# A change to a kernel

A Trainium2 kernel in Tile. Each change is traced through the code before it is run; then its result is given, and at the end why.

## The inputs

From the reference program:

~~~python
D_MODEL = 1024
BATCH = 1
SEQ = 1024
DEPTH = 2
N_MIXERS = 3
EXPAND = 2
D_INNER = EXPAND * D_MODEL
GLA_HEADS = 4
GLA_DK = D_MODEL // GLA_HEADS
GLA_DV = D_INNER // GLA_HEADS
GLA_RANK = 16
GLA_GATE_NORM = 16.0
GLA_CHUNK = 64
DSA_HEADS = 16
DSA_HEAD_DIM = D_INNER // DSA_HEADS
IDX_HEADS = 8
IDX_DIM = 64
TOPK_MAX = 256
Q_BLOCK = 128
ATTN_SCALE = DSA_HEAD_DIM ** -0.5
INDEX_SCALE = (IDX_HEADS ** -0.5) * (IDX_DIM ** -0.5)
CONV_WIDTH = 31
ROPE_THETA = 500000.0
DSA_ROT_DIM = DSA_HEAD_DIM // 4
IDX_ROT_DIM = IDX_DIM // 4
PLE_DIM = 256
ALPHA = (2 * DEPTH) ** 0.25
BETA = (8 * DEPTH) ** -0.25
NORM_EPS = 1e-5
GLA_IN = 2 * GLA_HEADS * GLA_DK + 2 * D_INNER + GLA_RANK
DSA_IN = 2 * D_INNER + 2 * DSA_HEAD_DIM + IDX_HEADS * IDX_DIM + IDX_DIM + IDX_HEADS
CONV_IN = 3 * D_INNER
kernel_name = 'hybrid_gla_dsa_conformer_deepnorm'
_drawn_inputs = setup_inputs
def setup_inputs(seed: int = 0) -> dict:
    key = jax.random.key(seed)
    ks = jax.random.split(key, 24)
    n_gla = len(range(0, DEPTH, N_MIXERS))
    n_dsa = len(range(1, DEPTH, N_MIXERS))
    n_conv = len(range(2, DEPTH, N_MIXERS))
    def normal(k, shape, scale):
        return jax.random.normal(k, shape, jnp.float32) * scale
    x = normal(ks[0], (BATCH, SEQ, D_MODEL), 1.0)
    p = normal(ks[1], (DEPTH, BATCH, SEQ, PLE_DIM), 1.0)
    offsets = jax.random.randint(ks[2], (BATCH, 1), 0, 1024, dtype=jnp.int32)
    positions = offsets + jnp.arange(SEQ, dtype=jnp.int32)[None, :]
    return {
        'x': x,
        'p': p,
        'positions': positions,
        'gla_w_in': normal(ks[3], (n_gla, D_MODEL, GLA_IN), D_MODEL ** -0.5),
        'gla_w_a2': normal(ks[4], (n_gla, GLA_RANK, GLA_HEADS * GLA_DK), GLA_RANK ** -0.5),
        'gla_b_a': normal(ks[5], (n_gla, GLA_HEADS * GLA_DK), 0.1),
        'gla_gn_g': 1.0 + normal(ks[6], (n_gla, D_INNER), 0.02),
        'gla_w_out': normal(ks[7], (n_gla, D_INNER, D_MODEL), BETA * D_INNER ** -0.5),
        'dsa_w_in': normal(ks[8], (n_dsa, D_MODEL, DSA_IN), D_MODEL ** -0.5),
        'dsa_w_out': normal(ks[9], (n_dsa, D_INNER, D_MODEL), BETA * D_INNER ** -0.5),
        'conv_w_in': normal(ks[10], (n_conv, D_MODEL, CONV_IN), D_MODEL ** -0.5),
        'conv_dw_w': normal(ks[11], (n_conv, CONV_WIDTH, D_INNER), CONV_WIDTH ** -0.5),
        'conv_dw_b': normal(ks[12], (n_conv, D_INNER), 0.02),
        'conv_ln_g': 1.0 + normal(ks[13], (n_conv, D_INNER), 0.02),
        'conv_ln_b': normal(ks[14], (n_conv, D_INNER), 0.02),
        'conv_w_out': normal(ks[15], (n_conv, D_INNER, D_MODEL), BETA * D_INNER ** -0.5),
        'ln_g': 1.0 + normal(ks[16], (DEPTH, D_MODEL), 0.02),
        'ln_b': normal(ks[17], (DEPTH, D_MODEL), 0.02),
        'ple_w': normal(ks[18], (DEPTH, PLE_DIM, D_MODEL), 0.5 * PLE_DIM ** -0.5),
        'ple_gate_w': normal(ks[19], (DEPTH, D_MODEL, D_MODEL), D_MODEL ** -0.5),
    }
def setup_inputs(seed=0):
    import zlib
    import numpy as np
    out = dict(_drawn_inputs(seed))
    spreads = {}
    factors = {'gla_w_a2': 2.724, 'gla_b_a': 6.041, 'gla_gn_g': 8.0}
    for name, (base, spread) in spreads.items():
        noise = np.random.default_rng([zlib.crc32(name.encode()), seed]).standard_normal(out[name].shape)
        drawn = base * np.exp(spread * noise) if base else spread * noise
        out[name] = __import__('jax').numpy.asarray(drawn.astype(out[name].dtype))
    for name, factor in factors.items():
        out[name] = (out[name] * factor).astype(out[name].dtype)
    return out
~~~

## The kernel

This version passes the check below. Parts that the changes do not touch are left out, as marked.

~~~python
import heapq
import math
from contextlib import ExitStack
import concourse.bass as bass
import concourse.tile as tile
from concourse import mybir
from concourse._compat import with_exitstack
F32 = mybir.dt.float32
F32R = mybir.dt.float32r
BF16 = mybir.dt.bfloat16
F16 = mybir.dt.float16
I32 = mybir.dt.int32
U8 = mybir.dt.uint8
AF = mybir.ActivationFunctionType
OP = mybir.AluOpType
PSUM = bass.MemoryType.PSUM
D = 1024
L = 1024
NH = 2
HT = 512
NK = 8
GH = 4
ALPHA = 4.0 ** 0.25
EPS = 1e-5
# ... lines 25 to 36 left out
IDX_FREQ = HEAD_FREQ[0::2]
class NotReady(Exception):
    pass
class Flow:
    def __init__(self, nc):
        self.pe = nc.tensor
        self.now, self.n, self.heap, self.pacers = 0.0, 0, [], []
    def mm(self, out, lhsT, rhs, start, stop):
        n = out.shape[-1] if len(out.shape) == 2 else math.prod(out.shape[1:])
        slow = lhsT.dtype == F32 or n < 256
        self.pe.matmul(out, lhsT, rhs, start=start, stop=stop)
        self.now += n * (4 if slow else 1) / 2400.0
    def transpose(self, out, in_, ident):
        self.pe.transpose(out, in_, ident)
        self.now += 0.109
    def at(self, t, fn):
        heapq.heappush(self.heap, (t, self.n, fn))
        self.n += 1
    def after(self, dt, fn):
        self.at(self.now + dt, fn)
    def chain(self, *steps):
        (_, first), rest = steps[0], steps[1:]
        first()
        if rest:
            self.after(rest[0][0], lambda: self.chain((0, rest[0][1]), *rest[1:]))
    def req(self, *have):
        if not all(have):
            raise NotReady
    def ordered(self, steps):
        count = [0]
        def wrap(i, f):
            def g():
                self.req(count[0] == i)
                f()
                count[0] += 1
            return g
        return [wrap(i, f) for i, f in enumerate(steps)]
    def one(self, late):
        t, _, fn = heapq.heappop(self.heap)
        try:
            fn()
            return True
        except NotReady:
            late.append((max(t, self.now) + 0.3, fn))
            return False
    def put_back(self, late):
        for t, fn in late:
            self.at(t, fn)
    def pace(self):
        late = []
        while self.heap and self.heap[0][0] <= self.now:
# ... lines 88 to 91 left out
    def need(self, have):
        late = []
        while not have():
            if self.one(late):
                self.put_back(late)
                late = []
        self.put_back(late)
    def drain(self):
        late = []
        while self.heap:
            if self.one(late):
                self.put_back(late)
                late = []
        assert not late
    def run(self, *gens):
        for g in gens:
            for _ in g:
                self.pace()
class Weights:
# ... lines 111 to 113 left out
        self.due = 0.0
        self.staged, self.parts = {}, {}
# ... lines 116 to 118 left out
    def step(self):
        if self.ns >= min(self.nu + 2, len(self.seq)):
            return False
        n, i = self.ns, self.part
        if i == 0:
            self.loads(n + 1)
            self.parts[n] = tuple(self.pool.tile([128, 1024], F32R, tag=t, name=t, bufs=4) for t in ("whi", "wlo"))
        st = self.staged[n]
        hi, lo = self.parts[n]
        c = slice((i % 2) * 512, (i % 2) * 512 + 512)
        if i < 2:
            self.nc.scalar.activation(hi[:, c], st[:, c], AF.Copy)
        else:
            self.nc.vector.tensor_sub(lo[:, c], st[:, c], hi[:, c].bitcast(F32))
        self.part = (i + 1) % 4
        if i == 3:
            self.staged.pop(n)
            self.ns += 1
            self.loads(self.ns + 2)
        return True
    def loads(self, upto):
        while self.nd < min(upto, len(self.seq)):
            st = self.pool.tile([128, 1024], F32, tag="wst", name="wst", bufs=2)
            self.nc.sync.dma_start(st, self.seq[self.nd][1])
            self.staged[self.nd] = st
            self.nd += 1
# ... lines 145 to 150 left out
class Background:
    def __init__(self):
        self.gen, self.gap, self.due = None, 0.0, 0.0
    def set(self, gen, gap):
        self.gen, self.gap = gen, gap
# ... lines 156 to 159 left out
    def step(self):
        try:
            next(self.gen)
        except StopIteration:
            self.gen = None
# ... lines 165 to 168 left out
def trunk_kernel(ctx, tc, x_tok, x_T, p_T, pos, freq, g_q, g_k, g_v, g_z, g_a, g_a2, g_ba, g_gn, g_o,
# ... lines 170 to 172 left out
    fl = Flow(nc)
    mm, after, chain = fl.mm, fl.after, fl.chain
    cp = ctx.enter_context(tc.tile_pool(name="cp", bufs=1))
    wp = ctx.enter_context(tc.tile_pool(name="wp", bufs=1))
    xp = ctx.enter_context(tc.tile_pool(name="xp", bufs=1))
    dp = ctx.enter_context(tc.tile_pool(name="dp", bufs=1, space=bass.MemoryType.DRAM))
    ctx.enter_context(tc.manual_schedule())
    def open_pool(stack, name, **kw):
        return stack.enter_context(tc.tile_pool(name=name, bufs=1, reuse_waits="tile", **kw))
# ... lines 182 to 195 left out
    for half in range(NH):
# ... lines 197 to 213 left out
    def last_outs(half):
        return [((6, 7), ch) for ch in range(2)] if half == 0 else [((7,), ch) for ch in range(2)]
    def do_keys(outs):
        return [(("do", j, ch), d_o[j // 2, ch, j % 2]) for js, ch in outs for j in js]
    dq = lambda h: (("dq", h), d_q[h])
    dz = lambda h: (("dz", h), d_z[h])
    for half in range(NH):
# ... lines 221 to 229 left out
    W = Weights(nc, wp, seq)
    bg = Background()
    fl.pacers += [W.pace, bg.pace]
    negs = cp.tile([128, 128], F32, name="negs")
    iota = negs.bitcast(I32)
    pool.iota(iota, pattern=[[1, 128]], base=0, channel_multiplier=-1)
    ident = cp.tile([128, 128], F32, name="ident")
    dve.tensor_scalar(ident, iota, 0.0, None, op0=OP.is_equal)
    cmask = cp.tile([128, 128], U8, name="cmask")
    dve.tensor_scalar(cmask, iota, 0.0, None, op0=OP.is_ge)
    fmask = cp.tile([128, 128], U8, name="fmask")
    dve.tensor_scalar(fmask, iota, 0.0, None, op0=OP.is_gt)
    pool.memset(negs, NEG)
    zeros = cp.tile([128, 128], F32, name="zeros")
    pool.memset(zeros, 0.0)
    mhalf = cp.tile([128, 4], F32, name="mhalf")
    dve.memset(mhalf, -0.5)
    kflip = cp.tile([128, 8], F32, name="kflip")
    pool.iota(kflip, pattern=[[128, 8]], base=-254, channel_multiplier=1, allow_small_or_imprecise_dtypes=True)
    ba = cp.tile([128, 8], F32, name="ba")
    gn = cp.tile([128, 16], F32, name="gn")
    lngb = cp.tile([128, 2, 2, 8], F32, name="lngb")
    fq = cp.tile([128, 4], F32, name="fq")
# ... lines 253 to 262 left out
    bias_t = {T: cp.tile([128, 128 * T + 128], BF16, name=f"bias{T}") for T in range(4)}
    x2s = dp.tile([NK, 128, L], F32, name="x2s")
    rope_s = dp.tile([4, 128, L], F32, name="rope_s")
    kv_s = dp.tile([6, 128, HT], F32, name="kv_s")
# ... lines 267 to 270 left out
    def lo_part(lo, src, hi):
        dve.tensor_sub(lo, src, hi.bitcast(F32))
    def split(hi, lo, src, done=None):
        def second():
            lo_part(lo, src, hi)
            if done:
                done()
        chain((0, lambda: act.activation(hi, src, AF.Copy)), (0.9, second))
    def x_tile():
        return xp.tile([128, HT], F32R, tag="x", name="x", bufs=18)
    class XT:
        def __init__(self):
            self.t = [None] * NK
        def put(self, k, src, alloc=None):
# ... lines 285 to 292 left out
        st = xp.tile([128, HT], F32, tag="xst", name="xst", bufs=2)
# ... lines 294 to 297 left out
        ps = pbank()
# ... lines 299 to 310 left out
        st = wp.tile([128, NK, 16], F32, tag="wsm", name="wsm")
# ... lines 312 to 320 left out
        ps = pbank()
# ... lines 322 to 388 left out
    def v_phase(u, X):
        h = u["h"]
        banks = [pbank(), pbank()] + [pp.tile([128, 512], F32, tag="U", name="U", bufs=2) for _ in range(2)]
        for c in range(4):
            hi, lo = W.take(("v", h, c))
            for t in range(4):
# ... lines 395 to 403 left out
                if c == 3:
                    vh, vl = t2k("v", F32R), t2k("v", F32R)
# ... lines 406 to 442 left out
    def core_steps(u):
        h, half = u["h"], u["half"]
# ... lines 445 to 447 left out
        u["ss"] = lp.tile([128, 4], F32, tag="ss", name="ss", bufs=2)
        u["rs"] = lp.tile([128, 4], F32, tag="rs", name="rs", bufs=2)
        st = {}
# ... lines 451 to 454 left out
        def make_S(c):
            parts = [[lp.tile([128, 512], F32R, tag=f"S{n}{d}", name="S") for n in "hl"] for d in range(2)]
            def high(d):
                return lambda: act.activation(parts[d][0], R[h][:, d], AF.Copy, scale=Dt[:, d, c:c + 1])
            def low(d):
                def f():
                    dve.scalar_tensor_tensor(parts[d][1], R[h][:, d], Dt[:, d, c:c + 1], parts[d][0].bitcast(F32),
                                             op0=OP.mult, op1=OP.subtract)
                    if d:
                        st["S", c] = parts
                        st["made", c] = True
                return f
            chain((0, high(0)), (0.6, high(1)), (0.5, low(0)), (0.6, low(1)))
        def s1(c):
            def f():
                cs = slice(c * 128, c * 128 + 128)
                if c == 0 and half:
                    make_S(0)
                tr = pp.tile([128, 3, 128], F32, tag="tr", name="tr")
                for d in range(2):
                    mm(tr[:, 0], k[:, d, cs], q[:, d, cs], d == 0, d == 1)
                if makes_state(c):
                    for d in range(2):
                        fl.transpose(tr[:, 1 + d], k[:, d, cs], ident)
                Af = Afs[c % 2]
                Ah = lp.tile([128, 128], F32R, tag="Ah", name="Ah", bufs=2)
                Al = lp.tile([128, 128], F32R, tag="Al", name="Al", bufs=2)
                kh = lp.tile([128, 2, 128], F32R, tag="kh", name="kh")
                kl = lp.tile([128, 2, 128], F32R, tag="kl", name="kl")
                def a():
                    dve.copy_predicated(Af, cmask, tr[:, 0])
                    if makes_state(c):
                        act.activation(kh, tr[:, 1:3], AF.Copy)
                def b():
                    if makes_state(c):
                        lo_part(kl, tr[:, 1:3], kh)
                        st["kt", c] = kh, kl
                    act.activation(Ah, Af, AF.Copy)
                def d_():
                    lo_part(Al, Af, Ah)
                    st["A", c] = Ah, Al
                chain((0, a), (0.6, b), (0.7, d_))
            return f
        def s2(c):
            def f():
                if not makes_state(c):
                    return
                fl.req(("kt", c) in st, v[c] is not None, not has_state(c) or ("made", c) in st)
                kh, kl = st.pop(("kt", c))
                vh, vl = v[c]
                for d in range(2):
                    ps = pp.tile([128, 512], F32, tag="U", name="U", bufs=2)
                    mm(ps, kh[:, d], vh, True, False)
                    mm(ps, kh[:, d], vl, False, False)
                    mm(ps, kl[:, d], vh, False, True)
                    if has_state(c):
                        dve.scalar_tensor_tensor(R[h][:, d], R[h][:, d], Dt[:, d, c:c + 1], ps,
# ... lines 512 to 519 stand in the diff
                cs = slice(c * 128, c * 128 + 128)
                fl.req(("A", c) in st, v[c] is not None, not has_state(c) or ("S", c) in st)
                Ah, Al = st.pop(("A", c))
                vh, vl = v[c]
                ps = pp.tile([128, 512], F32, tag="o", name="o")
                ops = [(Ah, vh), (Al, vh), (Ah, vl)]
                if has_state(c):
                    for d, (sh, sl) in enumerate(st.pop(("S", c))):
                        ops += [(qh[:, d, cs], sh), (ql[:, d, cs], sh), (qh[:, d, cs], sl)]
                for i, (l, r) in enumerate(ops):
                    mm(ps, l, r, i == 0, i == len(ops) - 1)
                ot = lp.tile([128, 512], F32, tag="ot", name="ot", bufs=2)
                dve.tensor_copy(ot, ps)
# ... lines 533 to 543 stand in the diff
                    fl.transpose(ps[:, b], ot[:, b * 128:b * 128 + 128], ident)
                uf = lp.tile([128, 4, 128], F32, tag="uf", name="uf", bufs=2)
                uh, ul = t2k("u", F32R), t2k("u", F32R)
                def done():
                    u["u"][c] = uh, ul
                    if c == 3:
                        pool.tensor_scalar(u["rs"], u["ss"], 1.0 / 512.0, EPS, op0=OP.mult, op1=OP.add)
                        pool.tensor_tensor(u["rs"], u["rs"], mhalf, op=OP.pow)
# ... lines 552 to 559 stand in the diff
            ps = pbank()
            n = 0
            for b in range(nb):
                uh, ul = U(t, b)
                hi, lo = parts[b // 2]
                ws = slice((b % 2) * 512, (b % 2) * 512 + 512)
                for l, r in ((uh, hi), (uh, lo), (ul, hi)):
                    mm(ps, l, r[:, ws], n == 0, n == 3 * nb - 1)
                    n += 1
                if b < nb - 1:
                    yield
            ys = y[:, t, ch * 512:ch * 512 + 512]
            if rs is not None:
                dve.scalar_tensor_tensor(ys, ps, rs[:, t:t + 1], ys, op0=OP.mult, op1=OP.add)
            else:
                dve.tensor_add(ys, ps, ys)
            if norm is not None:
                norm(t)
            yield
    def out_phase(u, y, norm=None):
        def U(t, b):
            fl.need(lambda: u["u"][t] is not None)
# ... lines 582 to 588 stand in the diff
            st = xp.tile([128, HT], F32, tag="xst", name="xst", bufs=2)
            nc.sync.dma_start(st, p_T[layer, k, :, half * HT:half * HT + HT])
            ph, pl = alloc(), alloc()
            after(3.0, lambda ph=ph, pl=pl, st=st: split(ph, pl, st))
            P.append((ph, pl))
        return P
    def norm_steps(y, np_):
# ... lines 596 to 599 left out
        def norm(t):
            def power():
                pool.tensor_scalar(rstd[:, t:t + 1], mv[:, t, 1:2], EPS, 1.0, op0=OP.add, op1=OP.mult)
                pool.tensor_tensor(rstd[:, t:t + 1], rstd[:, t:t + 1], mhalf[:, :1], op=OP.pow)
# ... lines 604 to 608 left out
            def apply():
                dve.tensor_scalar(y[:, t], y[:, t], mv[:, t, 0:1], rstd[:, t:t + 1],
                                  op0=OP.subtract, op1=OP.mult)
                f_done[t] = True
            chain((0, stats), (2.0, apply))
        return norm, f_done
    def tail(layer, Pt, y, y_done, final, tp, xps, x_alloc, tmp, turned=None):
        ple = [tp.tile([128, 4, HT], F32, tag="z", name="ple", bufs=2) for _ in range(2)]
        X1 = [None] * NK
        X = XT()
        def xpose(k):
            fl.need(lambda: all(y_done))
            ps = xps()
            for t in range(4):
                fl.transpose(ps[:, t * 128:t * 128 + 128], y[:, t, k * 128:k * 128 + 128], ident)
            X1[k] = tp.tile([128, HT], F32, tag="v", name="x1", bufs=8)
# ... lines 625 to 627 left out
        for c in range(2):
            hi, lo = W.take(("p", layer, c))
            for b in range(4):
                ps = pbank()
                n = 0
                for k in range(2):
                    ph, pl = Pt[k]
                    bs = slice(k * 512 + b * 128, k * 512 + b * 128 + 128)
                    for l, r in ((hi, ph), (hi, pl), (lo, ph)):
                        mm(ps, l[:, bs], r, n == 0, n == 5)
                        n += 1
                    if k == 0:
                        yield
                dve.tensor_copy(ple[c][:, b], ps)
                yield
                if c == 1:
                    xpose(2 * b)
                    yield
                    xpose(2 * b + 1)
                    yield
        if turned is not None:
            turned.append(True)
        for b in range(NK):
            def ev(ps, b=b):
                sg = tmp()
                def gated():
                    dve.tensor_mul(sg, sg, ple[b // 4][:, b % 4])
# ... lines 655 to 657 left out
            yield from fm_block(("t", layer, b), X, ev)
    def rope_tables():
        pi, pf, r, kk = (t.rearrange("p d t -> p (d t)") for t in R)
        s = pi
        nc.sync.dma_start(pi.bitcast(I32), bass.AP(tensor=pos.tensor, offset=pos.offset, ap=[[0, 128], [1, L]]))
        yield
        yield
        dve.tensor_copy(pf, pi.bitcast(I32))
        for i in range(2):
            dve.tensor_scalar(r, pf, fq[:, 2 * i:2 * i + 1], None, op0=OP.mult)
            yield
            dve.tensor_scalar(kk, r, 1.0 / (2.0 * math.pi), MAGIC, op0=OP.mult, op1=OP.add)
            dve.tensor_scalar(kk, kk, -MAGIC, None, op0=OP.add)
            for c in TWO_PI:
                yield
                dve.scalar_tensor_tensor(r, kk, -c, r, op0=OP.mult, op1=OP.add)
            dve.tensor_scalar(r, r, 3.1415925, -3.1415925, op0=OP.min, op1=OP.max)
            yield
            act.activation(s, r, AF.Sin)
            act.activation(kk, r, AF.Sin, scale=0.5)
            act.activation(kk, kk, AF.Square)
            yield
            yield
            dve.tensor_scalar(s, s, fq[:, 2 * i + 1:2 * i + 2], None, op0=OP.mult)
            dve.tensor_scalar(kk, kk, -2.0, 1.0, op0=OP.mult, op1=OP.add)
            yield
            nc.sync.dma_start(rope_s[2 * i + 1], s)
            nc.sync.dma_start(rope_s[2 * i], kk)
            yield
            yield
# ... lines 688 to 700 left out
    def small_head(half, X, f32t, alloc, qalloc, tmp, spsum, kih, kil, res):
        hs = slice(half * HT, half * HT + HT)
# ... lines 703 to 719 left out
        def weights():
            pt = spsum()
# ... lines 722 to 740 left out
    def small_kv(half, X, f32t, alloc, tmp, spsum, kh, kl, vh, vl, res):
        hs = slice(half * HT, half * HT + HT)
        ch, sh = alloc(F32), alloc(F32)
        nc.sync.dma_start(ch[0:32], rope_s[0, 0:32, hs])
        nc.sync.dma_start(sh[0:32], rope_s[1, 0:32, hs])
        kf, vf = f32t(), f32t()
        def ev_k(ps):
            def done():
                res["k"] = True
            act.activation(kf, ps, AF.Copy)
            rope(kf[0:32], ch[0:32], sh[0:32], swap_h, tmp, lambda: split(kh, kl, kf, done))
        yield from fm_block(("dk",), X, ev_k)
        def ev_v(ps):
            def turn():
                pt = spsum()
                for t in range(4):
                    fl.transpose(pt[:, t * 128:t * 128 + 128], vf[:, t * 128:t * 128 + 128], ident)
                def done():
                    res["v"] = True
                split(vh, vl, pt, done)
            chain((0, lambda: act.activation(vf, ps, AF.Copy)), (1.2, turn))
        yield from fm_block(("dv",), X, ev_v)
    def index_steps(T, sc, res, kih, kil, ipsum, rtile):
        n = (T + 1) * 128
        t = T % 4
        def step(i, a):
            def f():
                fl.req(res["q"][i] is not None, "w" in res, "ki" in res)
                e = min(n - a, 512)
                e2 = max(e, 256)
                ps = ipsum()
                q = res["q"][i][:, t * 128:t * 128 + 128]
                mm(ps[:, :e2], q, kih[:, a:a + e2], True, False)
                mm(ps[:, :e2], q, kil[:, a:a + e2], False, True)
                r = rtile()
                w = res["w"][:, t, i:i + 1]
                d = sc[:, a:a + e]
                def add():
                    if i == 0:
                        dve.tensor_scalar(d, r[:, :e], w, None, op0=OP.mult)
                    else:
                        dve.scalar_tensor_tensor(d, r[:, :e], w, d, op0=OP.mult, op1=OP.add)
                    if i == 7 and a + 512 >= n:
                        dve.copy_predicated(sc[:, n - 128:], fmask, negs)
                chain((0, lambda: act.activation(r[:, :e], ps[:, :e], AF.Relu)), (0.8, add))
            return f
        return fl.ordered([step(i, a) for i in range(8) for a in range(0, n, 512)])
    def topk_steps(Ts, scs, sp, junk, tmp, on_act=()):
# ... lines 789 to 825 left out
        for b in range(30, -1, -1):
# ... lines 827 to 833 left out
            for j in on_act if b else ():
                n = scs[j].shape[1]
                act.activation(junk()[:, :n], scs[j], AF.Sign, bias=cand[:, j:j + 1].bitcast(F32),
# ... lines 837 to 847 left out
        for j in range(nt):
            n = scs[j].shape[1]
# ... lines 850 to 853 left out
            dve.tensor_scalar(rem[:, j:j + 1], cnt[:, j:j + 1], -1.0, float(TOPK), op0=OP.mult, op1=OP.add)
            e = tmp()[:, :n]
            c = tmp()[:, :n]
            dve.tensor_scalar(e, scs[j], th, None, op0=OP.is_equal)
            yield
            dve.tensor_tensor_scan(c, e, e, 0.0, op0=OP.add, op1=OP.max)
            yield
            dve.scalar_tensor_tensor(c, c, rem[:, j:j + 1], e, op0=OP.is_le, op1=OP.mult)
            yield
            dve.scalar_tensor_tensor(c, scs[j], th, c, op0=OP.is_gt, op1=OP.add)
            yield
            dve.tensor_scalar(bias_t[Ts[j]], c, -1.0, HIDE, op0=OP.add, op1=OP.mult)
            yield
    def causal_bias(T):
        n = 128 * T
        if n:
            pool.memset(bias_t[T][:, :n], 0.0)
        dve.tensor_scalar(bias_t[T][:, n:n + 128], fmask, -HIDE, None, op0=OP.mult)
    def spread(steps, start, length):
        for i, f in enumerate(steps):
# ... lines 874 to 886 stand in the diff
                    W.loads(W.ns + 2)
                    wah = narrow(g_a, 16, lp.tile([128, 1024], F32R, tag="e2", name="wah"))
                    if half == 0:
                        nc.sync.dma_start(ba, g_ba)
                        nc.sync.dma_start(gn, g_gn)
                        nc.sync.dma_start(lngb, ln_gb)
# ... lines 893 to 913 stand in the diff
            for t in range(4):
                pool.tensor_scalar(y[:, t], y[:, t], ALPHA, 0.0, op0=OP.mult, op1=OP.add)
        if half == 0:
            for T in range(2):
                causal_bias(T)
        for h, u in enumerate(units):
            if h == 0:
                fl.run(v_phase(u, X))
                for _ in feeder:
                    pass
                ps = narrow_mm(X, u.pop("wah"))
                A = t2k("ah", F32R, 4), t2k("ah", F32R, 4)
# ... lines 926 to 932 stand in the diff
                        if i == 3:
                            fl.need(lambda: ready)
                            g_phase(u, A)
                        yield
                fl.run(first_z(), qk_phase(u, X))
                load_y()
                if half == 0:
                    bg.finish()
            else:
                fl.need(lambda: "w2" in u)
                g_phase(u, A)
                fl.run(v_phase(u, X), qk_phase(u, X))
            bulk, n = [], 0
            if h:
                bulk.append(out_phase(units[h - 1], y))
                n += 4
            if h < GH - 1:
                g_load(h + 1)
# ... lines 951 to 963 stand in the diff
            bg.finish()
        def gate_x(k):
            if k < 4:
                return t2k("u", F32R), t2k("u", F32R)
            if k < 6:
                return tuple(lp.tile([128, 512], F32R, tag=f"S{n}{k - 4}", name="S") for n in "hl")
            if k == 6:
                gate_x.q = [lp.tile([128, 2, HT], F32R, tag=t, name=t) for t in ("qh", "ql")]
            return tuple(t[:, k - 6] for t in gate_x.q)
        X = XT()
        def final(b, t, X=X, hs=hs):
            nc.sync.dma_start(x2s[b, :, hs], t)
            X.put(b, t)
        fl.run(tail(0, Pt, y, y_done, final, lp, ups, gate_x,
                    lambda: lp.tile([128, HT], F32, tag="uf", name="sg", bufs=2)))
        if half == 0:
            alloc = lambda dt=F32R: t2k("v", dt)
            zz = [lp.tile([128, 4, HT], F32, tag="z", name="zz", bufs=2) for _ in range(2)]
            zi = iter([zz[i // 4][:, i % 4] for i in range(8)])
            f32t = lambda: next(zi)
            tmp = lambda: lp.tile([128, HT], F32, tag="uf", name="rt", bufs=2)
            res = {}
            kih, kil = alloc(), alloc()
            fl.run(small_head(0, X, f32t, alloc, lambda: t2k("u", F32R), tmp, ups, kih, kil, res))
            kh, kl, vh, vl = alloc(), alloc(), alloc(), alloc()
            scs = [sc0[:, 0:384], sc0[:, 384:896]]
# ... lines 990 to 996 stand in the diff
            bg.set(topk_steps([2, 3], scs, cp, lambda: lp.tile([128, 512], BF16, tag="tkj", name="tkj"),
                              lambda: lp.tile([128, HT], F16, tag="tk", name="tk", bufs=2)), 3.0)
        else:
            fl.drain()
    layer0.close()
    ctx1 = ctx.enter_context(ExitStack())
    l1 = open_pool(ctx1, "l1")
    pp = open_pool(ctx1, "pp1", space=PSUM)
    psum[:] = [pp, 2]
    for T in range(4, 8):
        bias_t[T] = l1.tile([128, 128 * T + 128], BF16, name=f"bias{T}")
    kT = [l1.tile([128, L], F32R, name=f"kT{i}") for i in range(2)]
    vT = [l1.tile([128, 8, 128], F32R, name=f"vT{i}") for i in range(2)]
    tabs = [l1.tile([32, HT], F32, name=f"tab{i}") for i in range(2)]
    scp = ExitStack()
    sp = open_pool(scp, "sc")
    scs = [sp.tile([128, 128 * T + 128], F32, name=f"sc{T}") for T in range(4, 8)]
    def spsum():
        return pp.tile([128, 512], F32, tag="S", name="S", bufs=3)
    def small_tile(tag, dt=F32, bufs=2):
        return l1.tile([128, HT], dt, tag=tag, name=tag, bufs=bufs)
    tmp1 = lambda: small_tile("uf")
    tmp2 = lambda: small_tile("rt")
    def q_phase(st, h, X):
        def ev(ps):
            qf = small_tile("qf")
            fl.need(lambda: h < 3 or st.get(("A", h - 3)) == 3)
# ... lines 1024 to 1026 left out
            act.activation(qf, ps, AF.Copy)
            rope(qf[0:32], tabs[0], tabs[1], swap_h, tmp2, lambda: split(qh, ql, qf, done))
        yield from fm_block(("dq", h), X, ev)
    def dz_phase(st, h, X):
        def ev(ps):
            fl.need(lambda: h < 3 or ("u", h - 3, 1) in st)
# ... lines 1033 to 1038 left out
    def load_x2(X, y, half):
# ... lines 1040 to 1045 left out
        X.y = y()
        st = load(0)
        for k in range(NK):
            nxt = load(k + 1) if k + 1 < NK else None
# ... lines 1050 to 1055 left out
        ps = pbank()
# ... lines 1057 to 1060 left out
    def attend(st, h, half, ap):
        stats = lambda n: ap.tile([128, 1], F32, tag="st" + n, name="st" + n, bufs=8)
        def get(*keys):
            fl.req(*(k in st for k in keys))
            return [st[k] for k in keys]
        def A(t):
            def f():
                T = 4 * half + t
                n = 128 * T + 128
                (qh, ql), = get(("q", h))
                fl.req(h < 2 or st["tr"] >= (h - 1) * len(trs))
                st["A", h] = t
                ts_ = slice(t * 128, t * 128 + 128)
                P = ap.tile([128, n], F32, tag=f"P{t}", name="P", bufs=2)
                mx, sm = stats("m"), stats("s")
                lim = 3.0e38
                for a in range(0, n, 512):
# ... lines 1078 to 1080 left out
                    for i, (l, r) in enumerate(((qh, kT[0]), (qh, kT[1]), (ql, kT[0]))):
                        mm(ps[:, :e2], l[:, ts_], r[:, a:a + e2], i == 0, i == 2)
                    dve.tensor_tensor_reduce(P[:, a:a + e], ps[:, :e], bias_t[T][:, a:a + e], op0=OP.add, op1=OP.min,
                                             scale=-ATTN_SCALE, scalar=lim, accum_out=mx)
                    lim = mx
                def scaled():
                    dve.reciprocal(sm, sm)
                    pool.tensor_scalar(P, P, sm, 0.0, op0=OP.mult, op1=OP.add)
# ... lines 1089 to 1093 left out
        def tr(p, j2):
            def f():
                Ps = get(*(("P", h, 2 * p + a) for a in range(2)))
                fl.req(st["tr"] - st["pv"] < 2 + half, st["tr"] - st["ev"] < 2)
                st["tr"] += 1
                pt = pp.tile([128, 2, 2, 128], F32, tag="pt", name="pt", bufs=2)
                for jj in range(2):
                    j = 2 * j2 + jj
                    for a in range(2):
                        src = zeros
                        if j <= 4 * half + 2 * p + a:
                            src = Ps[a][:, j * 128:j * 128 + 128]
                        fl.transpose(pt[:, jj, a], src, ident)
                ph = ap.tile([128, 2, 256], F32R, tag="ph", name="ph", bufs=2 + half)
                pl = ap.tile([128, 2, 256], F32R, tag="pl", name="pl", bufs=2 + half)
                def done():
                    st["PT", h, p, j2] = ph, pl
                    st["ev"] += 1
                split(ph, pl, pt.rearrange("p j a s -> p j (a s)"), done)
            return f
        def pv(p, j2, last):
            def f():
                (ph, pl), *z = get(("PT", h, p, j2), *([("z", h)] if last else []))
                fl.req(h < 6 - half or st["out"] >= h - (5 - half))
                st["pv"] += 1
                if p == 0 and j2 == 0:
                    st["o", h] = pp.tile([128, HT], F32, tag="o", name="o")
                    st["uhl", h] = tuple(ap.tile([128, HT], F32R, tag="u", name="u", bufs=12 - 2 * half)
                                         for _ in range(2))
                o = st["o", h]
                ps = slice(p * 256, p * 256 + 256)
                for jj in range(2):
                    j = 2 * j2 + jj
                    for i, (l, r) in enumerate(((vT[0], ph), (vT[0], pl), (vT[1], ph))):
                        mm(o[:, ps], l[:, j], r[:, jj], j == 0 and i == 0, last and jj == 1 and i == 2)
                if last:
# ... lines 1130 to 1133 left out
                    dve.scalar_tensor_tensor(uf[:, ps], o[:, ps], 0.5, z[0][:, ps], op0=OP.mult, op1=OP.mult)
                    after(0.6, lambda: split(uh[:, ps], ul[:, ps], uf[:, ps], done))
# ... lines 1136 to 1141 left out
        return [fl.ordered(x) for x in ([A(t) for t in range(4)], trs, pvs)]
    def dsa_out(st, js, ch, y, norm=None):
        parts = [W.take(("do", j, ch)) for j in js]
        def U(t, b):
# ... lines 1146 to 1151 left out
    def gate_tiles(tp):
        for tag, bufs in (("z", 3), ("qf", 2), ("rt", 2)):
            for _ in range(bufs):
                yield small_tile(tag, F32R, bufs)
        for _ in range(2):
            yield x_tile()
        while True:
            yield tp.tile([128, HT], F32R, tag="gx", name="gx", bufs=7)
    ixp = ExitStack()
    ip = open_pool(ixp, "ip")
    alloc = lambda dt=F32R: ip.tile([128, HT], dt, tag="v", name="v", bufs=4)
    f32t = lambda: ip.tile([128, HT], F32, tag="zf", name="zf", bufs=3)
    kI = [ip.tile([128, L], F32R, name=f"kI{i}") for i in range(2)]
    for i in range(2):
        nc.sync.dma_start(kI[i][:, 0:HT].bitcast(F32), kv_s[i])
    nb = slice(HT, L)
    res, st = {}, {}
    fl.run(small_head(1, X, f32t, alloc, lambda: ip.tile([128, HT], F32R, tag="u", name="qi", bufs=8), tmp2,
                      spsum, kI[0][:, nb], kI[1][:, nb], res))
    for i in range(2):
        nc.sync.dma_start(kT[i][:, 0:HT].bitcast(F32), kv_s[2 + i])
        nc.sync.dma_start(vT[i][:, 0:4].rearrange("p t d -> p (t d)").bitcast(F32), kv_s[4 + i])
    rt = lambda: ip.tile([128, HT], F32, tag="rt", name="rt", bufs=3)
    steps = [f for T in range(4, 8) for f in index_steps(T, scs[T - 4], res, kI[0], kI[1], spsum, rt)]
    spread(steps, fl.now + 2.0, 50.0)
    v0, v1 = (vT[i][:, 4:].rearrange("p t d -> p (t d)") for i in range(2))
    fl.run(small_kv(1, X, f32t, alloc, tmp2, spsum, kT[0][:, nb], kT[1][:, nb], v0, v1, res))
    X = XT()
    for _ in load_x2(X, lambda: xp.tile([128, 4, D], F32, tag="y", name="y"), 0):
        fl.now += 0.5
        fl.pace()
    y = X.y
    fl.run(q_phase(st, 0, X), dz_phase(st, 0, X), q_phase(st, 1, X))
    fl.drain()
    ixp.close()
    for half in range(NH):
        hs = slice(half * HT, half * HT + HT)
        atp = ExitStack()
# ... lines 1190 to 1196 stand in the diff
        S = [attend(st, h, half, ap) for h in range(16)]
        core = 11.2 if half else 4.7
        start = fl.now
        spread(S[0][0], start, 3.0)
        start += 1.0
        for h in range(16):
            outs = slot_outs(half, h)
            n = (h + 2 < 16) + (h + 1 < 16) + sum(len(js) for js, _ in outs)
            dur = n * B + core
            A_next = S[h + 1][0] if h + 1 < 16 else []
            _, trs, pvs = S[h]
# ... lines 1208 to 1211 left out
        for h in range(16):
# ... lines 1213 to 1217 left out
            fl.run(*bulk)
            for js, ch in slot_outs(half, h):
                fl.run(dsa_out(st, js, ch, y))
        Pt = load_p(1, half, lambda: small_tile("q", F32R, 6))
        norm, y_done = norm_steps(y, l1)
        for js, ch in last_outs(half):
            fl.run(dsa_out(st, js, ch, y, norm if ch else None))
        fl.drain()
# ... lines 1226 to 1231 left out
        tail_gen = tail(1, Pt, y, y_done, lambda b, t, hs=hs: nc.sync.dma_start(out[b * 128:(b + 1) * 128, hs], t),
                        tp, spsum, lambda k: (next(gx), next(gx)), tmp1, turned)
        if half == 0:
            X = XT()
            feeder = load_x2(X, lambda: xp.tile([128, 4, D], F32, tag="y", name="y"), 1)
            due = [fl.now + 8.0]
            def feed_more(now):
# ... lines 1239 to 1246 left out
        fl.drain()
# ... lines 1248 to 1309 left out
~~~

## The check

Each version is built for the chip and then run in the instruction-level simulator with its race detector on. The run must end, and the outputs must be finite and agree with the reference within bounds. A version can fail by a data race, a semaphore race, a deadlock, NaN or inf, wrong values, a read of memory that it has not written, or a refusal by the build. The simulator fills memory that was never written with NaN and refuses most reads of bytes that still belong to an earlier tile. Tile gives a tile its slot at its first write; tiles of one tag take their slots in the order in which the code first writes them, while other ready work may be reordered; a deadlock over slots is found when the kernel is built. The race detector takes semaphore waits and drains, with what follows from them, as order. Queue order serves between TensorE's matmuls and transposes, except in the row-tile case below; on another engine it does not order a compute instruction's write after an earlier compute instruction's read, whatever the distance. It also counts as data races, when nothing orders them, two engines on one PSUM bank and 32-partition quadrant, reads included; two matmuls from different row tiles of one tiling mode into one bank and quadrant; and two Pool instructions in which different Q7 cores both read or both write the same 16 partitions, the cores being counted from each operand's start partition. A wait on an engine's compute instruction covers its earlier compute instructions. Most reads of SBUF or PSUM bytes last written under another tensor's name are refused, padding included.

## Change 1, to the kernel above

~~~diff
--- before.py
+++ after.py
@@ -512,8 +512,6 @@
                                                  op0=OP.mult, op1=OP.add)
                     else:
                         dve.tensor_copy(R[h][:, d], ps)
-                if c < 3:
-                    after(1.6, lambda: make_S(c + 1))
             return f
         def s3(c):
             def f():
@@ -533,11 +531,14 @@
                 junk = lp.tile([128, 512], BF16, tag="junk", name="junk")
                 act.activation(junk, ps, AF.Square, accum_out=u["ss"][:, c:c + 1])
                 st["o", c] = ot
+                u["late"] = c == 3
+                if c < 3:
+                    after(0.3, lambda: make_S(c + 1))
             return f
         def s4(c):
             def f():
                 cs = slice(c * 128, c * 128 + 128)
-                fl.req(("o", c) in st, "z" in u)
+                fl.req(("o", c) in st, "z" in u, h == 0 or u["prev"].get("out", 0) > c)
                 ot = st.pop(("o", c))
                 ps = pp.tile([128, 4, 128], F32, tag="oT", name="oT")
                 for b in range(4):
@@ -552,8 +553,8 @@
                 chain((0, lambda: dve.tensor_mul(uf, ps, u["z"][:, :, cs])),
                       (0.8, lambda: split(uh, ul, uf.rearrange("p b t -> p (b t)"), done)))
             return f
-        return fl.ordered([s1(0), s2(0), s1(1), s3(0), s2(1), s1(2), s3(1), s2(2), s1(3), s4(0), s3(2), s4(1), s2(3),
-                s3(3), s4(2), s4(3)])
+        return fl.ordered([s1(0), s2(0), s3(0), s1(1), s4(0), s2(1), s3(1), s1(2), s4(1), s2(2), s3(2), s1(3), s4(2),
+                           s2(3), s3(3), s4(3)])
     def accumulate(parts, U, y, ch, rs=None, norm=None):
         nb = 2 * len(parts)
         for t in range(4):
@@ -582,7 +583,10 @@
             return tuple(p[:, b * 128:b * 128 + 128] for p in u["u"][t])
         for ch in range(2):
             parts = [W.take(("o", u["h"], ch, 0)), W.take(("o", u["h"], ch, 1))]
-            yield from accumulate(parts, U, y, ch, u["rs"], norm if ch else None)
+            for i, _ in enumerate(accumulate(parts, U, y, ch, u["rs"], norm if ch else None)):
+                if ch:
+                    u["out"] = (i + 1) // 4
+                yield
     def load_p(layer, half, alloc):
         P = []
         for k in range(2):
@@ -874,13 +878,10 @@
             fl.at(start + length * (i + 0.5) / len(steps), f)
     B = 512 * 24 / 2400.0
     ups = lambda: pp.tile([128, 512], F32, tag="U", name="U", bufs=2)
-    X = None
-    for half in range(NH):
-        hs = slice(half * HT, half * HT + HT)
-        W.loads(W.ns + 1)
+    def start_half(half):
         X = XT()
         units = [{"half": half, "h": h, "last": half == NH - 1, "v": [None] * 4, "u": [None] * 4} for h in range(GH)]
-        def feed(X=X, half=half):
+        def feed():
             for k in range(NK):
                 put = load_x(X, k, half)
                 if k == 1:
@@ -893,21 +894,35 @@
                         nc.sync.dma_start(fq, freq)
                 if k == 3:
                     g_load(0)
+                if half:
+                    yield
                 put()
                 yield
             g_split(units[0])
             units[0]["wah"] = wah()
             yield
-        feeder = feed()
-        next(feeder)
-        W.step()
-        next(feeder)
+        return X, units, feed()
+    def feed_by(feeder, start, gap):
+        due = [start]
         def feed_more(now):
-            try:
-                next(feeder)
-            except StopIteration:
-                fl.pacers.remove(feed_more)
+            if now >= due[0]:
+                due[0] = now + gap
+                try:
+                    next(feeder)
+                except StopIteration:
+                    fl.pacers.remove(feed_more)
         fl.pacers.append(feed_more)
+    for half in range(NH):
+        hs = slice(half * HT, half * HT + HT)
+        W.loads(W.ns + 1)
+        if half == 0:
+            X, units, feeder = start_half(0)
+            next(feeder)
+            W.step()
+            next(feeder)
+            feed_by(feeder, 0.0, 0.0)
+        else:
+            X, units, feeder = nxt
         y = xp.tile([128, 4, D], F32, tag="y", name="y")
         def load_y(y=y, half=half):
             nc.sync.dma_start(y, x_tok[half * HT:(half + 1) * HT, :].rearrange("(t p) d -> p t d", p=128))
@@ -926,7 +941,7 @@
                 ready = []
                 split(A[0], A[1], ps, lambda: ready.append(1))
                 if half == 0:
-                    bg.set(rope_tables(), 1.2)
+                    bg.set(rope_tables(), 1.7)
                 def first_z():
                     zp = z_phase(u, X)
                     for i, _ in enumerate(zp):
@@ -951,13 +966,14 @@
                 after(8.0, lambda u=units[h + 1]: g_split(u))
                 bulk.append(z_phase(units[h + 1], X))
                 n += 4
+            u["prev"] = units[h - 1]
             steps = core_steps(u)
             spread(steps, fl.now, n * B + 15.5)
             fl.run(*bulk)
             if h == GH - 1:
                 Pt = load_p(0, half, lambda: t2k("ah", F32R, 4))
             else:
-                fl.drain()
+                fl.need(lambda: u.get("late"))
         norm, y_done = norm_steps(y, lp)
         fl.run(out_phase(units[-1], y, norm))
         if half:
@@ -990,7 +1006,15 @@
             rt = lambda: lp.tile([128, HT], F32, tag="ot", name="rl", bufs=2)
             steps = [f for T in (2, 3) for f in index_steps(T, scs[T - 2], res, kih, kil, ups, rt)]
             spread(steps, fl.now + 1.5, 2 * B + 4.5)
-            fl.run(small_kv(0, X, f32t, alloc, tmp, ups, kh, kl, vh, vl, res))
+            nxt = start_half(1)
+            for _ in range(2):
+                next(nxt[2])
+            def kv():
+                for i, _ in enumerate(small_kv(0, X, f32t, alloc, tmp, ups, kh, kl, vh, vl, res)):
+                    if i == 8:
+                        feed_by(nxt[2], fl.now + 0.7, 0.8)
+                    yield
+            fl.run(kv())
             fl.drain()
             for i, t in enumerate((kih, kil, kh, kl, vh, vl)):
                 nc.sync.dma_start(kv_s[i], t.bitcast(F32))
@@ -1190,7 +1214,7 @@
         ap = open_pool(atp, "at")
         if half == 0:
             tk = lambda: sp.tile([128, L], F16, tag="tk", name="tk", bufs=2)
-            bg.set(topk_steps([4, 5, 6, 7], scs, l1, tk, tk, on_act=(1, 2, 3)), 1.7)
+            bg.set(topk_steps([4, 5, 6, 7], scs, l1, tk, tk, on_act=(1, 2, 3)), 1.8)
         else:
             fl.run(q_phase(st, 0, X), dz_phase(st, 0, X), q_phase(st, 1, X))
         st["tr"] = st["ev"] = st["pv"] = st["out"] = 0
~~~

### Trace

1. The diff, in order.
 - s2 loses `after(1.6, lambda: make_S(c + 1))`, and s3 gains it at 0.3. Tags Shl0/Shl1, buffers `R[h]`, `Dt`.
 - s3 sets `u["late"]`.
 - s4 gains a gate on `u["prev"]["out"] > c`. Tag `u`.
 - The step order changes.
 - `out_phase` counts `u["out"]`.
 - `start_half` and `feed_by` replace the inline feeder. The half-1 feeder starts during `small_kv`. Tags `x`, `xst`, `wst`, `e2`.
 - The gaps change for `rope_tables` and for `topk_steps`.
 - `u["prev"]` is added, and `fl.drain()` between heads becomes `fl.need(lambda: u.get("late"))`.

2. make_S. Does the S tile overwrite one still to be read? The tags have one buffer each. s3(c) pops `("S", c)` and emits its matmuls, and only then queues make_S(c+1). The earlier readers are therefore already in the code, and Tile waits on them. R[h] was updated in s2(c), which precedes s3(c). s2(c+1) requires `("made", c+1)`, so R is not overwritten before make_S reads it. This closes.

3. Order. The list is s1(0), s2(0), s3(0), s1(1), s4(0), s2(1), s3(1), s1(2), s4(1), s2(2), s3(2), s1(3), s4(2), s2(3), s3(3), s4(3). `ordered` allows step i only when `count[0] == i`, so s4(0) now holds back s2(1) and everything after it. `kh`, `kl` and `tr` have one buffer. s2(c) reads kh and kl before s1(c+1) allocates again, so this closes.

4. The `out` counter. `nb = 2 * 2 = 4`, so `accumulate` yields four times per t: three between b values and one after the DVE add. With ch = 1, i = 3 gives out = 1, i = 7 gives 2, i = 11 gives 3, and i = 15 gives 4. The value is set before the outer `yield`, so `pace` sees it at once. s4(3) of head h can therefore run no earlier than the pace after the last yield of `out_phase(units[h - 1])`.

5. `need(late)` for h = 0, 1, 2. Can it pop an empty heap? The bulk has ended, so out = 4 for the previous head, and z came in an earlier phase. The remaining steps become ready as chained events are popped. s3(3) sets late True, while s4(3) and its chain may remain. They fall into the next v_phase, about 20 us of matmuls. s4(3) uses oT, `uf`, `u` and z, not the two U tiles that v_phase holds. No fault for these heads.

6. Who writes `u["rs"]` before `out_phase` reads it? The only printed writes are in s4's `done`: `if c == 3:` then `pool.tensor_scalar(u["rs"], u["ss"], ...)` and the pow. The reader is `dve.scalar_tensor_tensor(ys, ps, rs[:, t:t + 1], ys, ...)`, first with t = 0. `U(t, b)` waits only for `u["u"][t]`, so for t = 0 it waits for s4(0)'s done, which does not write rs.

7. For h = 0, 1, 2 the reader comes in the next head's bulk, after g_phase, v_phase and qk_phase, so s4(3) and its 1.7 us chain have run. For h = 3 there is neither drain nor need: `Pt = load_p(...)`, `norm_steps`, then `fl.run(out_phase(units[-1], y, norm))` directly.

8. The old version at h = 3. The bulk is `out_phase(units[2])`: 96 matmuls x 0.213 = 20.5 us, plus about 17 us of core work paced inside it. The steps are spread over 4 x 5.12 + 15.5 = 36 us with nothing gated on out. The clock satisfies now = 20.5 + 17 x now/36, about 38.8 us, so the steps and the 1.7 us chain fit roughly within the bulk and the first few yields of the last phase. The order rests on timing alone.

9. The new version at h = 3. s4(3) cannot run before out = 4, at the bulk's last pace. Take that best case, with s3(3) emitted and s4(3) due at that pace. Call the clock after its transposes T0.
 - `chain((0, mul), (0.8, split))`: split is due at T0 + 0.8.
 - out_phase(units[3]), ch = 0, t = 0: b = 0 issues three matmuls of 512 columns, 0.64 us, then yields; pace at T0 + 0.64: nothing.
 - b = 1: pace at T0 + 1.28: split runs, and `after(0.9, second)` makes done due at T0 + 2.18.
 - b = 2: pace at T0 + 1.92: not due.
 - b = 3: `if b < nb - 1` is false, so no yield. The DVE instruction that reads `rs[:, 0:1]` is emitted at T0 + 2.56 with no pace before it.
 - The pace after it runs done and emits the Pool write of rs.

10. Could something pull done forward? `U(0, b)` calls `fl.need`, but `u["u"][0]` was set long before: s4(1) requires out > 1 and follows s4(0) by several steps, and the delays in s4(0)'s chain sum to 1.7 us. `need` with a true condition pops nothing. `load_p` queues events at 3.0 and issues no matmul. The bodies of `W.take` and the pacers, and part of `pace`, are left out; no printed call there shows an early pop of the heap. If s4(3) is later than assumed, the gap only widens.

11. What the read meets. `u["rs"]` is a fresh tile of tag `rs` with two buffers; its first write in the code now follows its first read. Tile orders accesses by code order, so no semaphore makes the DVE wait for the later Pool write. The slot's bytes are either unwritten or those of the head two earlier, under another tile. This happens in half 0 already.

12. The remaining places. Half-1 feed: `start_half(1)` allocates x tiles for the next half while layer 0's are still used. The body of `load_x` is left out, so the `x` count of 18 cannot be followed here. `feed_by` removes itself from `fl.pacers` at StopIteration, and the caller drains the leftover by `for _ in feeder`. `nxt` is assigned in half 0 and read in half 1. wah's tag `e2` is allocated early; its other users are left out. The changed gaps shift only when these steps are emitted.

13. Weighing. The S tiles, the order and the `out` counter close by the lines quoted. The fault that remains is certain by the printed clock: at the last head, `rs[:, 0:1]` is read before its first write, since the gate moves s4(3) past the bulk and `fl.need` in `U` covers `u["u"][0]` only. The forecast is a read of bytes that this tile has not written, met in half 0. The uncertainty is whether left-out pacing lines advance the heap.

Verdict before the run: it reads memory that it has not written, or goes out of bounds (chance of passing: 13 in 100).

### Result

The version read memory that it had not written, or went out of bounds.

~~~text
RuntimeError: Attempt to read data for sbuf tensor rs_3098 (id: 450) accessed memory that's potentially conflicting with
  - rs_1424 (line 449, id: 222)
~~~

## Trying a fix

Steps 6, 9 and 11 found it. rs_3098 (id 450) is the last head's rs tile, read unwritten; rs_1424 (id 222), created at line 449, is likely head 1's, in the same slot. Before the read, out_phase must wait for s4(3)'s done, as its U can.

~~~diff
--- before.py
+++ after.py
@@ -580,5 +580,5 @@
     def out_phase(u, y, norm=None):
         def U(t, b):
-            fl.need(lambda: u["u"][t] is not None)
+            fl.need(lambda: u["u"][t if b < 3 else 3] is not None)
             return tuple(p[:, b * 128:b * 128 + 128] for p in u["u"][t])
         for ch in range(2):
~~~

At b = 3, before rs is read, the need pops events until u["u"][3] is set; the same done call then emits both Pool writes of rs. The previous head's out is already 4, so s4(3) is not blocked and the heap cannot run empty first. Early popping changes only the order in which the code emits its instructions. What remains is the early half-1 feed, partly in left-out code, whose reads and values the first fault may have hidden. Chance of passing: 77 in 100.

The patched version passed the check.

The pass confirms that waiting for `u["u"][3]` at b = 3 puts both Pool writes of `rs` before its first read; the patched version was not run on a chip. This cures the fault and keeps the new order, the gate and the early feed. At the last head it gives up the pacing of events popped there. By the printed code a `fl.need` on `u["u"][3]` before the last `out_phase` would also put the writes first; it was not run. The remark on the early half-1 feed guessed at left-out lines.

## Why change 1 failed

The rule: Tile orders accesses by the order in which the code emits them, so a wait on `u["u"][0]` orders nothing about an `rs` that only the `done` of c == 3 writes; the message refuses a foreign tile's bytes. Before the change only timing protected the read. A chip would scale the first block by another head's stale values, since no semaphore waits for a later write; not run.

The trace in hindsight. The forecast and its cause were right; steps 6, 7, 9 and 10 decided it. Recounted, step 9's 0.64, 1.28, 1.92, 2.18 and 2.56 hold, as do step 4's 16 yields.

False: step 8, "about 38.8 us": the last step falls due at about 34.9 us, so the clock ends near the plain sum of bulk and core work. If every chunk makes state, the printed matmuls and transposes give about 15.8 us in half 0, so the clock ends near 36.3. Step 1, "Tags Shl0/Shl1": the tags are Sh0, Sl0, Sh1 and Sl1. Step 1 also says that the half-1 feeder starts during `small_kv`: `next(nxt[2])` runs twice before `fl.run(kv())`, and only the paced rest starts inside it, at `i == 8`. Step 12 says that `feed_by` removes itself from `fl.pacers`; it is the inner `feed_more` that does so.

The unprinted parts of `pace` and `W.take` left a doubt in step 10; the result shows that nothing ran `done` early enough. Step 12 rests on left-out lines; the failing run does not settle the feeder, but the patched version passed with it unchanged. In the kernel before change 1 the ungated s4(3) falls due at about 34.9 us, inside the bulk if the steps keep to their times.

To carry over. When a gate or a new order delays the step that writes a shared per-head tile, check that the condition its reader waits for cannot hold before the code has emitted that write, for the last head too, where no drain follows. A flag set in the same call as the write serves, as `u["u"][3]` does here.
